# A change to a kernel

A Trainium2 kernel in Tile. Each change is traced through the code before it is run; then its result is given, and at the end why.

## The inputs

From the reference program:

~~~python
D_MODEL = 1024
BATCH = 1
SEQ = 256
DEPTH = 2
N_HEADS_A = 8
HEAD_DIM_A = 64
D_A = N_HEADS_A * HEAD_DIM_A
ATTN_PATTERNS = ((128, 1), (512, 4), (2048, 16))
ATTN_BLOCK = 128
NUM_BUCKETS = 32
MAX_DISTANCE = 2048
N_HEADS_M = 4
HEAD_DIM_M = 128
D_M = N_HEADS_M * HEAD_DIM_M
CONV_K = 4
MLSTM_CHUNK = 128
P_IN = 3 * D_A + 2 * D_M
D_FF = 2816
N_EXPERTS = 8
TOP_K = 2
D_FF_E = 3584
N_DENSE = (DEPTH + 1) // 2
N_MOE = DEPTH // 2
ALPHA = (2.0 * DEPTH) ** 0.25
BETA = (8.0 * DEPTH) ** -0.25
LN_EPS = 1e-5
kernel_name = "hybrid_dilated_attn_mlstm_moe_deepnorm"
_drawn_inputs = setup_inputs
def setup_inputs(seed: int = 0) -> dict:
    key = jax.random.key(seed)
    ks = jax.random.split(key, 24)
    nrm = lambda k, shape, scale: jax.random.normal(k, shape, jnp.float32) * scale
    b_if = jnp.concatenate([nrm(ks[10], (DEPTH, N_HEADS_M), 0.1),
                            3.0 + 3.0 * jax.random.uniform(ks[11], (DEPTH, N_HEADS_M), jnp.float32)], axis=-1)
    return {
        "x": nrm(ks[0], (BATCH, SEQ, D_MODEL), 1.0),
        "rel_bias": nrm(ks[1], (NUM_BUCKETS, N_HEADS_A), 0.2),
        "w_in": nrm(ks[2], (DEPTH, D_MODEL, P_IN), D_MODEL ** -0.5),
        "w_gate": nrm(ks[3], (DEPTH, D_MODEL, 2 * D_MODEL), D_MODEL ** -0.5),
        "b_gate": nrm(ks[4], (DEPTH, 2 * D_MODEL), 0.02),
        "conv_w": nrm(ks[5], (DEPTH, CONV_K, D_M), CONV_K ** -0.5),
        "conv_b": nrm(ks[6], (DEPTH, D_M), 0.02),
        "w_qk_m": nrm(ks[7], (DEPTH, 2, N_HEADS_M, HEAD_DIM_M, HEAD_DIM_M), HEAD_DIM_M ** -0.5),
        "w_v_m": nrm(ks[8], (DEPTH, N_HEADS_M, HEAD_DIM_M, HEAD_DIM_M), HEAD_DIM_M ** -0.5),
        "w_if": nrm(ks[9], (DEPTH, 3 * D_M, 2 * N_HEADS_M), (3 * D_M) ** -0.5),
        "b_if": b_if,
        "m_norm_g": 1.0 + nrm(ks[12], (DEPTH, D_M), 0.02),
        "w_br_a": nrm(ks[13], (DEPTH, D_A, D_MODEL), D_A ** -0.5),
        "w_br_m": nrm(ks[14], (DEPTH, D_M, D_MODEL), D_M ** -0.5),
        "w_o": nrm(ks[15], (DEPTH, D_MODEL, D_MODEL), BETA * D_MODEL ** -0.5),
        "ln_g": 1.0 + nrm(ks[16], (DEPTH, 2, D_MODEL), 0.02),
        "ln_b": nrm(ks[17], (DEPTH, 2, D_MODEL), 0.02),
        "ffn_w13": nrm(ks[18], (N_DENSE, D_MODEL, 2 * D_FF), D_MODEL ** -0.5),
        "ffn_w2": nrm(ks[19], (N_DENSE, D_FF, D_MODEL), BETA * D_FF ** -0.5),
        "router_w": nrm(ks[20], (N_MOE, D_MODEL, N_EXPERTS), D_MODEL ** -0.5),
        "router_b": nrm(ks[21], (N_MOE, N_EXPERTS), 0.01),
        "exp_w13": nrm(ks[22], (N_MOE, N_EXPERTS, D_MODEL, 2 * D_FF_E), D_MODEL ** -0.5),
        "exp_w2": nrm(ks[23], (N_MOE, N_EXPERTS, D_FF_E, D_MODEL), BETA * D_FF_E ** -0.5),
    }
def setup_inputs(seed=0):
    import zlib
    import numpy as np
    out = dict(_drawn_inputs(seed))
    spreads = {}
    factors = {'rel_bias': 3.534, 'b_gate': 8.0, 'conv_b': 4.588, 'm_norm_g': 8.0, 'router_b': 22.345}
    for name, (base, spread) in spreads.items():
        noise = np.random.default_rng([zlib.crc32(name.encode()), seed]).standard_normal(out[name].shape)
        drawn = base * np.exp(spread * noise) if base else spread * noise
        out[name] = __import__('jax').numpy.asarray(drawn.astype(out[name].dtype))
    for name, factor in factors.items():
        out[name] = (out[name] * factor).astype(out[name].dtype)
    return out
~~~

## The kernel

This version passes the check below. Parts that the changes do not touch are left out, as marked.

~~~python
import math
from contextlib import ExitStack, nullcontext
import concourse.bass as bass
import concourse.tile as tile
from concourse import mybir
from concourse._compat import with_exitstack
F32 = mybir.dt.float32
BF16 = mybir.dt.bfloat16
F32R = mybir.dt.float32r
I32 = mybir.dt.int32
U32 = mybir.dt.uint32
AF = mybir.ActivationFunctionType
ALU = mybir.AluOpType
PSUM = mybir.MemoryType.PSUM if hasattr(mybir, "MemoryType") else bass.MemoryType.PSUM
P = 128
S = 256
D = 1024
DEPTH = 2
HA = 8
HM = 4
D_A = 512
D_M = 512
D_FF = 2816
E = 8
D_FE = 3584
CONV_K = 4
ALPHA = (2.0 * DEPTH) ** 0.25
EPS = 1e-5
KD = D // P
NB = 32
MAX_DISTANCE = 2048
NEG = -1.0e30
ROW = 512
NREL = 384
_PARAMS = [
# ... lines 36 to 38 left out
G = 32
NG = 3
CAP = G * NG
SECTIONS = ((0, 512), (2048, 384))
RING = ("ring",) * 4 + ("part",) * 6 + ("XL", "XH") + ("more",) * 2
class Stream:
    def __init__(self, tc, part_pool, part_bufs):
        self.tc, self.nc, self.behind = tc, tc.nc, None
        self.part_pool, self.part_bufs = part_pool, part_bufs
        self.pieces, self.parts = [], []
        self.raw, self.ready = {}, {}
        self.places, self.used = {}, {}
        self.loaded = self.split = self.taken = 0
        self.whole_i = -1
    def place(self, name, pool, tag, n, bufs=1):
        self.places[name] = (pool, tag, n, bufs)
        self.used[name] = 0
    def add(self, src, views, place="ring"):
        for n, v in enumerate(views):
            self.parts.append((len(self.pieces), v, n == len(views) - 1))
        self.pieces.append((src, place))
    def pump(self):
        while self.loaded < len(self.pieces):
            i = self.loaded
            src, place = self.pieces[i]
            if place not in self.places:
                return
            pool, tag, n, bufs = self.places[place]
            if self.used[place] == bufs:
                return
            self.used[place] += 1
            t = pool.tile([P, n], F32, name="w_raw", tag=tag, bufs=bufs)
# ... lines 71 to 75 left out
    def split_to(self, n):
        while self.split < min(n, len(self.parts)):
# ... lines 78 to 83 left out
            both = self.part_pool.tile([P, 2] + shape[1:], F32R, name="w_part", tag="w_part", bufs=self.part_bufs)
# ... lines 85 to 90 left out
            if last:
                self.done(i)
    def done(self, i):
        del self.raw[i]
        self.used[self.pieces[i][1]] -= 1
        self.pump()
    def whole(self):
        self.pump()
        self.whole_i = i = max(self.whole_i + 1, self.parts[-1][0] + 1 if self.parts else 0)
        return i, self.raw[i]
    def take(self, n):
        i = self.taken
        self.split_to(i + self.part_bufs)
        self.taken += n
        return [self.ready.pop(j) for j in range(i, i + n)]
    def get(self):
        return self.take(1)[0]
def cols_views(n, w):
    return [lambda r, i=i: r[:, :, i * w:(i + 1) * w] for i in range(n)]
def rows_views(n, h):
    return [lambda r, i=i: r[:, i * h:(i + 1) * h, :] for i in range(n)]
@with_exitstack
def hybrid_trunk_kernel(ctx: ExitStack, tc: tile.TileContext, *aps):
# ... lines 114 to 117 left out
    const = ctx.enter_context(tc.tile_pool(name="const", bufs=1))
    keep = ctx.enter_context(tc.tile_pool(name="keep", bufs=1))
    rawp = ctx.enter_context(tc.tile_pool(name="rawp", bufs=1))
    partp = ctx.enter_context(tc.tile_pool(name="partp", bufs=1))
    small = ctx.enter_context(tc.tile_pool(name="small", bufs=2))
    dram = ctx.enter_context(tc.tile_pool(name="dram", bufs=1, space=bass.MemoryType.DRAM))
    ps_es = ExitStack()
    ps = ps_es.enter_context(tc.tile_pool(name="ps", bufs=1, space=bass.MemoryType.PSUM))
    def bank(tag, shape, name):
        return ps.tile(shape, F32, name=name, tag=tag, bufs={"mm": 4, "at": 2, "ml": 2}[tag])
    x = keep.tile([P, 2, D], F32, name="x")
    cst = const.tile([P, 768], F32, name="cst")
# ... lines 130 to 139 left out
    RAW, PART = 4, 6
    st = Stream(tc, partp, PART)
    st.place("ring", rawp, "w_raw", 2048, RAW)
    def kview(w, c0, n):
        return w[:, c0:c0 + n].rearrange("(k p) f -> p k f", p=P)
    def rview(w, r0, n):
        return w[r0:r0 + n, :].rearrange("(k p) f -> p k f", p=P)
    def quarter(w, c0, views):
        for k0 in (0, 512):
            st.add(w[k0:k0 + 512, c0:c0 + 512].rearrange("(k p) f -> p k f", p=P), views)
    for l in range(DEPTH):
        w_in = a["w_in"][l]
        if l == 0:
            for k0 in range(0, D, 256):
                st.add(w_in[k0:k0 + 256, 1024:1536].rearrange("(k p) f -> p k f", p=P), rows_views(1, 2))
        else:
            quarter(w_in, 1024, rows_views(2, 2))
        for c0 in (1536, 0, 512, 2048):
# ... lines 158 to 160 left out
        for c0 in (0, 512):
            st.add(kview(a["w_br_a"][l], c0, 512), cols_views(2, 256))
            st.add(kview(a["w_br_m"][l], c0, 512), cols_views(2, 256))
        for r0 in range(0, D, 256):
            st.add(rview(a["w_o"][l], r0, 256), rows_views(2, 1))
        if l == 0:
            for c0 in (0, D_FF):
                st.add(kview(a["ffn_w13"][0], c0, 256), rows_views(2, 4))
            for c0 in range(256, D_FF, 512):
                quarter(a["ffn_w13"][0], c0, cols_views(2, 256))
                quarter(a["ffn_w13"][0], D_FF + c0, cols_views(2, 256))
            for r0 in range(0, D_FF, 256):
                st.add(rview(a["ffn_w2"][0], r0, 256), rows_views(2, 1))
    def add_experts(s):
        count = 0
        def to_ring(src):
            nonlocal count
            s.add(src, (), RING[count % len(RING)])
            count += 1
        for e in range(E):
            w13, w2 = a["exp_w13"][0, e], a["exp_w2"][0, e]
            for c0, w in SECTIONS:
                for u in range(2):
                    for k in range(KD):
                        to_ring(w13[k * P:(k + 1) * P, u * D_FE + c0:u * D_FE + c0 + 4 * w].unsqueeze(1))
            for r0 in range(0, D_FE, 256):
# ... lines 187 to 190 left out
    biasp = bias_es.enter_context(tc.tile_pool(name="biasp", bufs=1))
    bias0 = biasp.tile([P, HA, P], F32, name="bias0")
    bias1 = biasp.tile([P, HA, S], F32, name="bias1")
    rows = biasp.tile([80, P], F32, name="rows")
    nc.gpsimd.dma_start(rows[0:32], a["conv_w"].rearrange("l k (c p) -> (l k c) p", p=P))
    nc.gpsimd.dma_start(rows[32:40], a["conv_b"].rearrange("l (c p) -> (l c) p", p=P))
    nc.gpsimd.dma_start(rows[40:48], a["m_norm_g"].rearrange("l (c p) -> (l c) p", p=P))
    nc.gpsimd.dma_start(rows[48:80], a["b_gate"].rearrange("l (c p) -> (l c) p", p=P))
    nc.gpsimd.dma_start(cst[:, 128:768], a["cst"][:, 128:768])
    bif = biasp.tile([36, DEPTH], F32, name="bif")
    nc.gpsimd.dma_start(bif[0:4], a["b_if"][:, 0:4].rearrange("l h -> h l"))
    nc.gpsimd.dma_start(bif[32:36], a["b_if"][:, 4:8].rearrange("l h -> h l"))
    rb8 = const.tile([P, E], F32, name="rb8")
    rw = const.tile([P, KD, E], F32, name="rw")
    relb = biasp.tile([NB, HA], F32, name="relb")
    nc.gpsimd.dma_start(relb, a["rel_bias"])
    half_m = const.tile([P, 8], F32, name="half_m")
    nc.vector.memset(half_m, -0.5)
    sel4 = biasp.tile([4, HM, P], F32, name="sel4")
    nc.vector.tensor_scalar(sel4, ident[0:4, 0:4].unsqueeze(2).to_broadcast([4, HM, P]), -1.0, None, op0=ALU.mult)
    def rstd_of(var, n):
        ve = small.tile([P, 8], F32, name="ve", tag="ve")
        nc.vector.tensor_scalar(ve[:, :n], var, EPS, None, op0=ALU.add)
        rs = small.tile([P, 8], F32, name="rs", tag="rs")
        nc.gpsimd.tensor_tensor(rs[:, :n], ve[:, :n], half_m[:, :n], op=ALU.pow)
        return rs
    def new_xt():
        return (keep.tile([P, KD, S], F32R, name="xh", tag="XH"), keep.tile([P, KD, S], F32R, name="xl", tag="XL"))
    def transpose_x(xt, tt, j):
        pt = bank("at", [P, 4, P], "pt")
        for i in range(4):
            d = 4 * j + i
            nc.tensor.transpose(pt[:, i, :], x[:, tt, d * P:(d + 1) * P], ident)
        h, *l = (t[:, 4 * j:4 * j + 4, tt * P:(tt + 1) * P] for t in xt)
        nc.scalar.activation(h, pt, AF.Copy)
        if l:
            st.behind = nc.vector.tensor_sub(l[0], pt, h.bitcast(F32)).ins
    def load_ln(l, i, pool, tags=("lng", "lnb")):
        g = pool.tile([P, D], F32, name="lng", tag=tags[0], bufs=1)
        b = pool.tile([P, D], F32, name="lnb", tag=tags[1], bufs=1)
        for t, w in ((g, a["ln_g"]), (b, a["ln_b"])):
            src = w[l, i:i + 1, :]
            nc.gpsimd.dma_start(t, bass.AP(tensor=src.tensor, offset=src.offset, ap=[[0, P], [1, D]]))
        return g, b
    def norm_tile(tt, gb, acc=None, done=None):
        hs = [slice(h * 512, (h + 1) * 512) for h in range(2)]
        bs = small.tile([P, 2, 6], F32, name="bs", tag="bs")
        for h in range(2):
            xt = x[:, tt, hs[h]]
            if acc is not None:
                nc.vector.scalar_tensor_tensor(xt, xt, ALPHA, acc[h], op0=ALU.mult, op1=ALU.add)
            nc.vector.bn_stats(bs[:, h, :], xt)
        mv = small.tile([P, 2], F32, name="mv", tag="mv")
        nc.vector.bn_aggr(mv, bs)
        rs = rstd_of(mv[:, 1:2], 1)
        for h in range(2):
            xt = x[:, tt, hs[h]]
            nc.vector.scalar_tensor_tensor(xt, xt, mv[:, 0:1], gb[0][:, hs[h]], op0=ALU.subtract, op1=ALU.mult)
        for h in range(2):
            xt = x[:, tt, hs[h]]
            nc.vector.scalar_tensor_tensor(xt, xt, rs[:, 0:1], gb[1][:, hs[h]], op0=ALU.mult, op1=ALU.add)
            done(tt, h)
    def mm3(ps_ap, lh, ll, rh, rl, start, stop, **kw):
        nc.tensor.matmul(ps_ap, lh, rh, start=start, stop=False, **kw)
        nc.tensor.matmul(ps_ap, lh, rl, start=False, stop=False, **kw)
        nc.tensor.matmul(ps_ap, ll, rh, start=False, stop=stop, **kw)
    def w_cols(xt):
        pts = [bank("mm", [P, 2, S], "mm") for _ in range(2)]
        for q in range(2):
            for b in range(2):
# ... lines 261 to 269 left out
        return pts
    def row_block(acc, tt, lh, ll, part, start, stop):
        ts_ = slice(tt * P, (tt + 1) * P)
        hi, lo = part
        for h in range(2):
            hs = slice(h * 512, (h + 1) * 512)
            mm3(acc[h], lh[:, ts_], ll[:, ts_], hi[:, 0, hs], lo[:, 0, hs], start, stop)
    TAIL = 3
    def rows_product(lh, ll, n):
        acc = [[bank("mm", [P, 512], "mm") for _ in range(2)] for _ in range(2)]
        for k in range(n - TAIL):
            part = st.get()
            for tt in range(2):
                row_block(acc[tt], tt, lh[:, k, :], ll[:, k, :], part, k == 0, False)
        parts = st.take(TAIL)
        for tt in range(2):
            for i, part in enumerate(parts):
                k = n - TAIL + i
                row_block(acc[tt], tt, lh[:, k, :], ll[:, k, :], part, False, k == n - 1)
        return acc
    def post_norm(acc, gb, route=False):
        if route:
            new = (keep.tile([P, KD, S], F32, name="xt", tag="XH"),)
        else:
            new = new_xt()
        with tc.high_priority():
            for tt in range(2):
                norm_tile(tt, gb, acc[tt], lambda t, h: transpose_x(new, t, h))
            if route:
                for tt in range(2):
                    route_tile(tt, new[0])
        return new
    xt = new_xt()
    for tt in range(2):
        for h in range(2):
            transpose_x(xt, tt, h)
    col = biasp.tile([P, 80], F32, name="col")
    def channel_vectors():
        colp = bank("at", [P, 80], "colp")
        nc.tensor.transpose(colp, rows, ident[0:80, 0:80])
        nc.vector.tensor_copy(col, colp)
    def c_conv_w(l, k, c):
        i = (l * CONV_K + k) * 4 + c
        return col[:, i:i + 1]
    def c_conv_b(l, c):
        return col[:, 32 + l * 4 + c:33 + l * 4 + c]
    def c_norm(l, c):
        return col[:, 40 + l * 4 + c:41 + l * 4 + c]
    def c_gate(l, c):
        return col[:, 48 + l * 16 + c:49 + l * 16 + c]
    def relative_bias(mp):
        t = mp.tile([NB, 3, NREL], F32, name="relt", tag="gT")
        oh, logc, relr = t[:, 0, :], t[0:HA, 1, :], t[0:HA, 2, :]
        nc.gpsimd.dma_start(oh, a["oh"])
        nc.gpsimd.dma_start(logc, a["cst"][0:HA, 768:768 + NREL])
        row = dram.tile([HA, NREL], F32, name="rel_row")
        rel = dram.tile([HA, P * ROW], F32, name="rel")
        pb = bank("ml", [HA, NREL], "pb")
        nc.tensor.matmul(pb, relb, oh, start=True, stop=True)
        nc.vector.tensor_add(relr, pb, logc)
        nc.gpsimd.dma_start(row, relr)
        src = bass.AP(tensor=row.tensor, offset=row.offset, ap=[[0, P], [NREL, HA], [1, NREL - 1]])
        dst = bass.AP(tensor=rel.tensor, offset=rel.offset, ap=[[ROW + 1, P], [P * ROW, HA], [1, NREL - 1]])
        nc.gpsimd.dma_start(dst, src)
        rv = rel.rearrange("h (p j) -> p h j", p=P)
        nc.gpsimd.dma_start(bias0, rv[:, :, 255:255 + P])
        nc.gpsimd.dma_start(bias1, rv[:, :, 127:127 + S])
    tri_b = const.tile([P, P], BF16, name="tri_b")
    ones_b = const.tile([P, P], BF16, name="ones_b")
    def router_weights():
        src = a["router_b"]
        nc.gpsimd.dma_start(rb8, bass.AP(tensor=src.tensor, offset=src.offset, ap=[[0, P], [1, E]]))
        nc.gpsimd.dma_start(rw, a["router_w"][0].rearrange("(k p) e -> p k e", p=P))
        nc.vector.tensor_copy(tri_b, tri_lt)
        nc.vector.memset(ones_b, 1.0)
    gate = const.tile([P, 2, E], F32, name="gate")
    posm = const.tile([P, 2, E], F32, name="posm")
    sel = const.tile([P, 2, E], BF16, name="sel")
    cnti = const.tile([P, 1], I32, name="cnti")
    def route_tile(tt, xt):
        ts_ = slice(tt * P, (tt + 1) * P)
        pl = bank("ml", [P, E], "lg")
        for k in range(KD):
            nc.tensor.matmul(pl, xt[:, k, ts_], rw[:, k, :], start=(k == 0), stop=(k == KD - 1))
        r = small.tile([P, 8, 8], F32, name="route", tag="route")
        lg, mx, ixf, w, s1, s2 = (r[:, i, :] for i in range(6))
        ix = small.tile([P, 8], U32, name="ix8", tag="ix8")
        nc.vector.tensor_add(lg, pl, rb8)
        nc.vector.max(mx, lg)
        nc.vector.max_index(ix, mx, lg)
        nc.vector.tensor_copy(ixf, ix)
        nc.vector.tensor_scalar(s1, iota[:, 0:E], ixf[:, 0:1], None, op0=ALU.is_equal)
        nc.vector.tensor_scalar(s2, iota[:, 0:E], ixf[:, 1:2], None, op0=ALU.is_equal)
        nc.vector.tensor_add(sel[:, tt, :], s1, s2)
        pp = bank("ml", [P, 2, E], "pos")
        if tt == 0:
            nc.tensor.matmul(pp[:, 0, :], tri_b, sel[:, 0, :], start=True, stop=True)
        else:
            nc.tensor.matmul(pp[:, 0, :], ones_b, sel[:, 0, :], start=True, stop=False)
            nc.tensor.matmul(pp[:, 0, :], tri_b, sel[:, 1, :], start=False, stop=True)
            nc.tensor.matmul(pp[:, 1, :], ones_b, sel[:, 0, :], start=True, stop=False)
            nc.tensor.matmul(pp[:, 1, :], ones_b, sel[:, 1, :], start=False, stop=True)
        nc.vector.scalar_tensor_tensor(posm[:, tt, :], pp[:, 0, :], 1.0, sel[:, tt, :], op0=ALU.add, op1=ALU.mult)
        nc.vector.tensor_scalar(posm[:, tt, :], posm[:, tt, :], -1.0, None, op0=ALU.add)
        if tt:
            cnt = small.tile([P, 1], F32, name="cnt", tag="cnt")
            nc.vector.tensor_reduce(cnt, pp[:, 1, :], mybir.AxisListType.X, ALU.max)
            nc.vector.tensor_copy(cnti, cnt)
        nc.vector.tensor_sub(w[:, 2:3], mx[:, 1:2], mx[:, 0:1])
        nc.scalar.activation(w[:, 1:2], w[:, 2:3], AF.Exp)
        nc.vector.tensor_scalar(w[:, 3:4], w[:, 1:2], 1.0, None, op0=ALU.add)
        nc.vector.reciprocal(w[:, 0:1], w[:, 3:4])
        nc.vector.tensor_mul(w[:, 1:2], w[:, 1:2], w[:, 0:1])
        nc.vector.tensor_scalar(s2, s2, w[:, 1:2], None, op0=ALU.mult)
        nc.vector.scalar_tensor_tensor(gate[:, tt, :], s1, w[:, 0:1], s2, op0=ALU.mult, op1=ALU.add)
    def mixer(l, xt):
        es = ExitStack()
        mp = es.enter_context(tc.tile_pool(name=f"mix{l}", bufs=1, reuse_waits="tile"))
        sc = es.enter_context(tc.tile_pool(name=f"mixs{l}", bufs=2, reuse_waits="tile"))
        wqk = mp.tile([P, 2 * HM, P], F32, name="wqk")
        nc.gpsimd.dma_start(wqk, a["w_qk_m"][l].rearrange("j h d e -> d (j h) e"))
        wvm = mp.tile([P, HM, P], F32, name="wvm")
        nc.gpsimd.dma_start(wvm, a["w_v_m"][l].rearrange("h d e -> d h e"))
        wifs = mp.tile([P, 12, 8], F32, name="wifs")
        nc.gpsimd.dma_start(wifs, a["w_if"][l].rearrange("(c p) g -> p c g", p=P))
        wif = mp.tile([P, 12, 36], F32, name="wif")
        xm = mp.tile([P, HM, S], F32, name="xm")
        xc = mp.tile([P, HM, S], F32, name="xc")
        qT = mp.tile([P, 4, S], F32, name="qT")
        kT = mp.tile([P, 4, S], F32, name="kT")
        v = mp.tile([P, 2, D_A], F32, name="v")
        zT = mp.tile([P, HM, S], F32, name="zT")
        gT = mp.tile([P, 16, S], F32, name="gT")
        mq = mp.tile([P, HM, S], F32, name="mq")
        mk = mp.tile([P, HM, S], F32, name="mk")
        mv_ = mp.tile([P, HM, S], F32, name="mv_")
        mqkv = (mq, mk, mv_)
        vn = mp.tile([P, 2, HM, P + 1], F32, name="vn")
        ya = []
        def attention():
            ee, et = {}, {}
            def scores(i):
                mx = sc.tile([P, 4], F32, name="mx", tag="mx")
                sm = sc.tile([P, 4], F32, name="sm", tag="sm")
                for j in range(2):
                    h = 2 * i + j
                    hs = slice(64 * j, 64 * j + 64)
                    pt = bank("at", [P, 3 * P], "qk")
                    nc.tensor.matmul(pt[:, 0:P], qT[hs, i, 0:P], kT[hs, i, 0:P], start=True, stop=True)
                    nc.tensor.matmul(pt[:, P:], qT[hs, i, P:], kT[hs, i, :], start=True, stop=True)
                    e = ee[h] = sc.tile([P, 3 * P], F32, name="ee", tag="ee", bufs=2)
                    nc.vector.tensor_tensor_reduce(e[:, 0:P], pt[:, 0:P], bias0[:, h, :], 1.0, -3.0e38, ALU.add,
                                                   ALU.max, mx[:, 2 * j:2 * j + 1])
                    nc.vector.tensor_tensor_reduce(e[:, P:], pt[:, P:], bias1[:, h, :], 1.0, -3.0e38, ALU.add,
                                                   ALU.max, mx[:, 2 * j + 1:2 * j + 2])
                nm = sc.tile([P, 4], F32, name="nm", tag="nm")
                nc.vector.tensor_scalar(nm, mx, -1.0, None, op0=ALU.mult)
                for j in range(2):
                    e = ee[2 * i + j]
# ... lines 429 to 432 left out
                ri = sc.tile([P, 4], F32, name="ri", tag="ri")
# ... lines 434 to 439 left out
            def turn(i):
                for j in range(2):
                    e = ee.pop(2 * i + j)
                    pt = bank("at", [P, 3 * P], "eT")
                    for b in range(3):
                        nc.tensor.transpose(pt[:, b * P:(b + 1) * P], e[:, b * P:(b + 1) * P], ident)
                    t = et[2 * i + j] = sc.tile([P, 3 * P], F32, name="et", tag="et", bufs=2)
                    nc.vector.tensor_copy(t, pt)
            def values(i):
                if not ya:
                    ya.append(mp.tile([P, 4, S], F32R, name="yah", tag="wqk"))
                    ya.append(mp.tile([P, 4, S], F32R, name="yal", tag="xc"))
# ... lines 452 to 468 left out
        def mlstm():
# ... lines 470 to 509 left out
            rw4 = sc.tile([36, 5, S], F32, name="rw4", tag="rw4", bufs=1)
# ... lines 511 to 522 left out
            lfn = sc.tile([P, 2, 4], F32, name="lfn", tag="lfn", bufs=1)
# ... lines 524 to 543 left out
            gn = sc.tile([P, 2, 4], F32, name="gn", tag="gn", bufs=1)
            em = sc.tile([P, 2, 4], F32, name="em", tag="em", bufs=1)
# ... lines 546 to 548 left out
            st6 = sc.tile([P, 2 * HM, 6], F32, name="st6", tag="st6", bufs=1)
            mv = sc.tile([P, 2 * HM, 2], F32, name="mvm", tag="mvm", bufs=1)
            dd = {}
            yield
            def weights(h):
# ... lines 554 to 558 left out
                w = sc.tile([P, 3 * P], F32, name="wd", tag="wd")
# ... lines 560 to 564 left out
                d = dd[h] = sc.tile([P, 3 * P], F32, name="dd", tag="dd")
                nc.vector.scalar_tensor_tensor(d, psc, float(P) ** -0.5, w, op0=ALU.mult, op1=ALU.mult)
            def sums(h):
# ... lines 568 to 572 left out
                de = sc.tile([P, 2], F32, name="de", tag="de")
# ... lines 574 to 610 left out
        mg, ag = mlstm(), attention()
        def step(g):
            next(g, None)
# ... lines 614 to 648 left out
        for _ in ag:
            pass
        for _ in mg:
            pass
        gb = load_ln(l, 0, mp, ("qT", "kT"))
        ym = (mp.tile([P, HM, S], F32R, name="ymh", tag="v"), mp.tile([P, HM, S], F32R, name="yml", tag="mk"))
# ... lines 655 to 659 left out
        for c in range(2):
            for br, y in ((0, ya), (1, ym)):
                for b in range(2):
# ... lines 663 to 671 left out
                    if br == 0:
                        nc.vector.tensor_mul(t, pt, gsl)
                    else:
                        nc.vector.tensor_mul(gsl, pt, gsl)
                        nc.vector.tensor_add(t, t, gsl)
                        h = mgd[0][:, f0:f0 + 2, :]
                        nc.scalar.activation(h, t, AF.Copy)
                        nc.vector.tensor_sub(mgd[1][:, f0:f0 + 2, :], t, h.bitcast(F32))
        new = post_norm(rows_product(mgd[0], mgd[1], KD), gb, l == DEPTH - 1)
        es.close()
        return new
    def dense_ffn(l, xt):
        with tc.tile_pool(name="ffn", bufs=1, reuse_waits="tile") as fp, tc.tile_pool(name="ffns", bufs=2, reuse_waits="tile") as fs_:
            gb = load_ln(l, 1, fp)
            router_weights()
            nf = D_FF // P
            hh = fp.tile([P, nf, S], F32R, name="hh")
            hl = fp.tile([P, nf, S], F32R, name="hl")
            parts = st.take(4)
            for tt in range(2):
                ts_ = slice(tt * P, (tt + 1) * P)
                pag = bank("mm", [P, 2, S], "mm")
                for u in range(2):
                    for k in range(KD):
                        hi, lo = parts[2 * u + k // 4]
                        mm3(pag[:, u, :], xt[0][:, k, ts_], xt[1][:, k, ts_], hi[:, k % 4, :], lo[:, k % 4, :],
                            k == 0, k == KD - 1)
                sa = fs_.tile([P, S], F32, name="sr", tag="sr")
                nc.scalar.activation(sa, pag[:, 0, :], AF.Silu)
                nc.vector.tensor_mul(sa, sa, pag[:, 1, :])
                pt = bank("at", [P, 2, P], "hT")
                for b in range(2):
                    nc.tensor.transpose(pt[:, b, :], sa[:, b * P:(b + 1) * P], ident)
                nc.scalar.activation(hh[:, 0:2, ts_], pt, AF.Copy)
                nc.vector.tensor_sub(hl[:, 0:2, ts_], pt, hh[:, 0:2, ts_].bitcast(F32))
            for i in range(2, nf, 4):
                pa = w_cols(xt)
                sas = []
                for b in range(2):
                    sa = fs_.tile([P, 2, S], F32, name="sa", tag="sa", bufs=4)
# ... lines 712 to 714 left out
                for b in range(2):
# ... lines 716 to 719 left out
                    nc.vector.tensor_sub(hl[:, o, :], sa, hh[:, o, :].bitcast(F32))
            new = post_norm(rows_product(hh, hl, nf), gb)
        return new
    def experts(l, xt):
        es = ExitStack()
        ep = es.enter_context(tc.tile_pool(name="exp", bufs=1, reuse_waits="tile"))
        e2 = es.enter_context(tc.tile_pool(name="exps", bufs=2, reuse_waits="tile"))
        pe = es.enter_context(tc.tile_pool(name="pe", bufs=1, space=bass.MemoryType.PSUM, reuse_waits="tile"))
        gb = load_ln(l, 1, ep)
        def side(i, shape, name):
            return pe.tile(shape, F32, name=name, tag=("even", "odd")[i % 2])
        def aux(shape, name):
            return pe.tile(shape, F32, name=name, tag="aux", bufs=2)
        xh = ep.tile([P, 2, D], F32R, name="xnh")
        xl = ep.tile([P, 2, D], F32R, name="xnl")
        for tt in range(2):
            nc.scalar.activation(xh[:, tt], x[:, tt], AF.Copy)
            nc.vector.tensor_sub(xl[:, tt], x[:, tt], xh[:, tt].bitcast(F32))
        st.place("part", partp, "w_part", 2 * D, PART)
        st.place("XL", keep, "XL", 2 * D)
# ... lines 740 to 742 left out
        BATCHES = {0: (2, P), 2: (3, CAP), 5: (3, CAP)}
        def one_pass(s, base):
            pm = posm
            if base:
                pm = ep.tile([P, 2, E], F32, name="posb")
                nc.vector.tensor_scalar(pm, posm, float(-base), None, op0=ALU.add)
            hot = {}
            def one_hot(e):
                n, w = BATCHES[e]
                t = e2.tile([P, 2, n, w], F32R, name="oneh", tag="oneh")
                for tt in range(2):
                    nc.vector.tensor_tensor(t[:, tt], iota[:, 0:w].unsqueeze(1).to_broadcast([P, n, w]),
                                            pm[:, tt, e:e + n].unsqueeze(2).to_broadcast([P, n, w]), op=ALU.is_equal)
                hot[e] = t
            def gather(e):
                n, w = BATCHES[e]
                t = e2.tile([P, KD, n, w], F32, name="xe", tag="xe")
                for k in range(KD):
                    pt = aux([P, n, w], "xe")
                    ds_ = slice(k * P, (k + 1) * P)
                    for tt in range(2):
                        for i, src in enumerate((xh, xl)):
                            nc.tensor.matmul(pt, src[:, tt, ds_], hot[e][:, tt], start=(tt == 0 and i == 0),
                                             stop=(tt == 1 and i == 1))
                    if k % 2:
                        nc.scalar.activation(t[:, k], pt, AF.Copy)
                    else:
                        nc.vector.tensor_copy(t[:, k], pt)
                return t
            def turned_hot(e):
                o = e2.tile([P, 2, NG, 4, G], F32, name="hot4", tag="hot4", bufs=1)
                for tt in range(2):
                    for g in range(NG):
                        nc.vector.tensor_tensor(o[:, tt, g], iota[:, g * G:(g + 1) * G].unsqueeze(1).to_broadcast([P, 4, G]),
                                                pm[:, tt, e:e + 1].unsqueeze(2).to_broadcast([P, 4, G]), op=ALU.is_equal)
                t = e2.tile([P, NG, S], F32, name="oneT", tag="oneT", bufs=1)
                for g0, n in ((0, 2), (2, 1)):
                    pt = aux([P, 2, S], "oT")
                    for g in range(n):
                        for tt in range(2):
                            nc.tensor.transpose(pt[:, g, tt * P:(tt + 1) * P],
                                                o[:, tt, g0 + g].rearrange("p a b -> p (a b)"), ident)
                    nc.scalar.activation(t[:, g0:g0 + n], pt[:, 0:n], AF.Copy)
                return t
            def scatter(e, i, y, oneT):
                big, one = side(i, [P, NG, 2, 256], "sc"), aux([P, 2, 256], "sc1")
                for tt in range(2):
                    for g in range(NG):
                        for b in range(4):
                            o = big[:, b, tt] if b < NG else one[:, tt]
                            rows_ = slice(b * G, (b + 1) * G)
                            nc.tensor.matmul(o, oneT[rows_, g, tt * P:(tt + 1) * P], y[rows_, g], start=(g == 0),
                                             stop=(g == NG - 1), skip_group_check=True)
                for tt in range(2):
                    for b in range(4):
                        o = big[:, b, tt] if b < NG else one[:, tt]
                        xt_ = x[:, tt, b * 256:(b + 1) * 256]
                        nc.vector.scalar_tensor_tensor(xt_, o, gate[:, tt, e:e + 1], xt_, op0=ALU.mult, op1=ALU.add)
            def turn(hT, ht, sec):
                c0, w = SECTIONS[sec]
                n = w // P
                for g in range(NG):
                    pt = aux([P, 4, 4, G], "hT")
                    for i in range(n):
                        nc.tensor.transpose(pt[:, i].rearrange("p c t -> p (c t)"), ht[:, g, i * P:(i + 1) * P], ident)
                    dst = hT[:, c0 // P:c0 // P + 4 * n, g * G:(g + 1) * G].rearrange("p (c i) t -> p i c t", i=n)
                    nc.scalar.activation(dst, pt[:, 0:n], AF.Copy)
            with tc.high_priority():
                one_hot(0)
            xe = gather(0)
            if not base:
                nc.scalar.activation(x, x, AF.Copy, scale=ALPHA)
            todo = []
            def run_todo():
                for f in todo:
                    f()
                todo.clear()
            n_side = 0
            for e in range(E):
                if e in BATCHES:
                    cur, first_e = xe, e
                hT = e2.tile([P, D_FE // P, CAP], F32, name="hT", tag="hT", bufs=1)
                for sec, (c0, w) in enumerate(SECTIONS):
                    ht = e2.tile([P, NG, 512], F32, name="ht", tag="ht", bufs=1)
                    for u in range(2):
                        pt = side(n_side, [P, NG, 512], "ag")
                        n_side += 1
                        for k in range(KD):
                            i, piece = s.whole()
                            for g in range(NG):
                                for c in range(4):
                                    nc.tensor.matmul(pt[c * G:(c + 1) * G, g, 0:w],
                                                     cur[:, k, e - first_e, g * G:(g + 1) * G],
                                                     piece[:, 0, c * w:(c + 1) * w], start=(k == 0),
                                                     stop=(k == KD - 1), skip_group_check=True)
                            s.done(i)
                            if k == 2:
                                run_todo()
                        for g in range(NG):
                            if u == 0:
                                nc.scalar.activation(ht[:, g, 0:w], pt[:, g, 0:w], AF.Silu)
                            else:
                                nc.vector.tensor_mul(ht[:, g, 0:w], ht[:, g, 0:w], pt[:, g, 0:w])
                    todo.append(lambda hT=hT, ht=ht, sec=sec: turn(hT, ht, sec))
                if e + 1 in BATCHES:
                    one_hot(e + 1)
                    xe = gather(e + 1)
                oneT = turned_hot(e)
                acc = side(n_side, [P, NG, 512], "ye")
                nf = D_FE // P
                for f in range(0, nf, 2):
                    i, piece = s.whole()
                    for j in range(2):
                        for g in range(NG):
                            for b in range(4):
                                nc.tensor.matmul(acc[b * G:(b + 1) * G, g, 0:256], hT[:, f + j, g * G:(g + 1) * G],
                                                 piece[:, j, b * 256:(b + 1) * 256], start=(f + j == 0),
                                                 stop=(f + j == nf - 1), skip_group_check=True)
                    s.done(i)
                    if f == 4:
                        run_todo()
                y = e2.tile([P, NG, 256], F32, name="y", tag="y", bufs=1)
                for g in range(NG):
                    if g == 1:
                        nc.vector.tensor_copy(y[:, g], acc[:, g, 0:256])
                    else:
                        nc.scalar.activation(y[:, g], acc[:, g, 0:256], AF.Copy)
                todo.append(lambda e=e, i=n_side, y=y, oneT=oneT: scatter(e, i, y, oneT))
                n_side += 1
            run_todo()
        one_pass(st, 0)
        over = nc.values_load(cnti[0:1, 0:1], min_val=0, max_val=S)
        for base in range(CAP, S, CAP):
            with tc.If(over > base):
                s2 = Stream(tc, partp, PART)
                s2.place("ring", rawp, "w_raw", 2 * D, RAW)
# ... lines 879 to 882 left out
                add_experts(s2)
                one_pass(s2, base)
        for tt in range(2):
            norm_tile(tt, gb, None, lambda t, h: nc.sync.dma_start(
                out[0, t * P:(t + 1) * P, h * 512:(h + 1) * 512], x[:, t, h * 512:(h + 1) * 512]))
        es.close()
    xt = mixer(0, xt)
    xt = dense_ffn(0, xt)
    xt = mixer(1, xt)
    bias_es.close()
    ps_es.close()
    experts(1, xt)
def _constants():
    import numpy as np
    p = np.arange(P)
    c = np.zeros((P, 1152), np.float32)
    c[:, 0:128] = p[:, None] == p[None, :]
    c[:, 128:256] = p[:, None] <= p[None, :]
    c[:, 256:384] = 1.0
    c[:, 384:512] = p[:, None] < p[None, :]
    c[:, 512:640] = np.where(p[:, None] <= p[None, :], 0.0, NEG)
    c[:, 640:768] = p[None, :]
    dist = 255 - np.arange(NREL)
    d = np.maximum(dist, 0)
    n = (d <= 128).astype(int) + (d % 4 == 0) + (d % 16 == 0)
    n = np.where(dist >= 0, n, 0)
    c[:, 768:768 + NREL] = np.where(n > 0, np.log(np.maximum(n, 1)), NEG)[None, :]
    f = np.float32
    ex = NB // 2
    dm = np.maximum(d, ex).astype(f)
    lb = ex + (np.log(dm / f(ex)) / f(math.log(MAX_DISTANCE / ex)) * f(NB - ex)).astype(np.int32)
    bucket = np.where(d < ex, d, np.minimum(lb, NB - 1))
    oh = (np.arange(NB)[:, None] == bucket[None, :]).astype(np.float32)
    return c, oh
_OUTS = [((1, S, D), "float32")]
def kernel(**inputs):
    import numpy as _np
    import concourse.bacc as _bacc
    import concourse.tile as _tile
    from concourse import mybir as _mybir
    from concourse.bass_utils import run_bass_kernel_spmd as _run
    nc = _bacc.Bacc("TRN2", target_bir_lowering=False, num_devices=1)
    cst, oh = _constants()
    inputs = dict(inputs, cst=cst, oh=oh)
    arrays, args = {}, []
    for name in _PARAMS + ["cst", "oh"]:
        v = _np.ascontiguousarray(inputs[name])
        arrays[f"in_{name}_dram"] = v
        args.append(nc.dram_tensor(f"in_{name}_dram", v.shape, _mybir.dt.from_np(v.dtype), kind="ExternalInput").ap())
    for i, (shape, dtype) in enumerate(_OUTS):
        dt = _mybir.dt.from_np(_np.dtype(dtype))
        args.append(nc.dram_tensor(f"out_{i}_dram", shape, dt, kind="ExternalOutput").ap())
    with _tile.TileContext(nc, schedule_with_timeline_sim=True) as tc:
        hybrid_trunk_kernel(tc, *args)
    r = _run(nc, [arrays], core_ids=[0])
    got = tuple(r.results[0][f"out_{i}_dram"] for i in range(len(_OUTS)))
    return got[0]
~~~

## The check

Each version is built for the chip and then run in the instruction-level simulator with its race detector on. The run must end, and the outputs must be finite and agree with the reference within bounds. A version can fail by a data race, a semaphore race, a deadlock, NaN or inf, wrong values, a read of memory that it has not written, or a refusal by the build. The simulator fills memory that was never written with NaN and refuses most reads of bytes that still belong to an earlier tile. Tile gives a tile its slot at its first write; tiles of one tag take their slots in the order in which the code first writes them, while other ready work may be reordered; a deadlock over slots is found when the kernel is built.

## Change 1, to the kernel above

~~~diff
--- before.py
+++ after.py
@@ -11,6 +11,7 @@
 U32 = mybir.dt.uint32
 AF = mybir.ActivationFunctionType
 ALU = mybir.AluOpType
+PE = mybir.EngineType.PE
 PSUM = mybir.MemoryType.PSUM if hasattr(mybir, "MemoryType") else bass.MemoryType.PSUM
 P = 128
 S = 256
@@ -202,6 +203,7 @@
     nc.gpsimd.dma_start(bif[32:36], a["b_if"][:, 4:8].rearrange("l h -> h l"))
     rb8 = const.tile([P, E], F32, name="rb8")
     rw = const.tile([P, KD, E], F32, name="rw")
+    pow2 = const.tile([P, E], F32, name="pow2")
     relb = biasp.tile([NB, HA], F32, name="relb")
     nc.gpsimd.dma_start(relb, a["rel_bias"])
     half_m = const.tile([P, 8], F32, name="half_m")
@@ -342,10 +344,11 @@
         nc.gpsimd.dma_start(rw, a["router_w"][0].rearrange("(k p) e -> p k e", p=P))
         nc.vector.tensor_copy(tri_b, tri_lt)
         nc.vector.memset(ones_b, 1.0)
+        nc.gpsimd.dma_start(pow2, a["cst"][:, 1152:1160])
     gate = const.tile([P, 2, E], F32, name="gate")
     posm = const.tile([P, 2, E], F32, name="posm")
     sel = const.tile([P, 2, E], BF16, name="sel")
-    cnti = const.tile([P, 1], I32, name="cnti")
+    cnti = const.tile([P, 2], I32, name="cnti")
     def route_tile(tt, xt):
         ts_ = slice(tt * P, (tt + 1) * P)
         pl = bank("ml", [P, E], "lg")
@@ -372,8 +375,11 @@
         nc.vector.scalar_tensor_tensor(posm[:, tt, :], pp[:, 0, :], 1.0, sel[:, tt, :], op0=ALU.add, op1=ALU.mult)
         nc.vector.tensor_scalar(posm[:, tt, :], posm[:, tt, :], -1.0, None, op0=ALU.add)
         if tt:
-            cnt = small.tile([P, 1], F32, name="cnt", tag="cnt")
-            nc.vector.tensor_reduce(cnt, pp[:, 1, :], mybir.AxisListType.X, ALU.max)
+            cnt = small.tile([P, 2], F32, name="cnt", tag="cnt")
+            nc.vector.tensor_reduce(cnt[:, 0:1], pp[:, 1, :], mybir.AxisListType.X, ALU.max)
+            bits = small.tile([P, E], F32, name="bits", tag="bits")
+            nc.vector.scalar_tensor_tensor(bits, pp[:, 1, :], float(CAP - G), pow2, op0=ALU.is_gt, op1=ALU.mult)
+            nc.vector.tensor_reduce(cnt[:, 1:2], bits, mybir.AxisListType.X, ALU.add)
             nc.vector.tensor_copy(cnti, cnt)
         nc.vector.tensor_sub(w[:, 2:3], mx[:, 1:2], mx[:, 0:1])
         nc.scalar.activation(w[:, 1:2], w[:, 2:3], AF.Exp)
@@ -726,8 +732,11 @@
         e2 = es.enter_context(tc.tile_pool(name="exps", bufs=2, reuse_waits="tile"))
         pe = es.enter_context(tc.tile_pool(name="pe", bufs=1, space=bass.MemoryType.PSUM, reuse_waits="tile"))
         gb = load_ln(l, 1, ep)
-        def side(i, shape, name):
-            return pe.tile(shape, F32, name=name, tag=("even", "odd")[i % 2])
+        sides = [pe.tile([P, NG, 512], F32, name=f"side{i}") for i in range(2)]
+        for t in sides:
+            nc.vector.memset(t[:, NG - 1], 0.0)
+        def side(i):
+            return sides[i % 2]
         def aux(shape, name):
             return pe.tile(shape, F32, name=name, tag="aux", bufs=2)
         xh = ep.tile([P, 2, D], F32R, name="xnh")
@@ -785,7 +794,7 @@
                     nc.scalar.activation(t[:, g0:g0 + n], pt[:, 0:n], AF.Copy)
                 return t
             def scatter(e, i, y, oneT):
-                big, one = side(i, [P, NG, 2, 256], "sc"), aux([P, 2, 256], "sc1")
+                big, one = side(i).rearrange("p a (t b) -> p a t b", t=2), aux([P, 2, 256], "sc1")
                 for tt in range(2):
                     for g in range(NG):
                         for b in range(4):
@@ -817,6 +826,33 @@
                 for f in todo:
                     f()
                 todo.clear()
+            batches = 0
+            def batch(e, n, products, at):
+                nonlocal batches
+                batches += 1
+                pieces = [s.whole() for _ in range(n)]
+                if not base:
+                    index = {PE: (third >> e) & 1}
+                for k, (i, piece) in enumerate(pieces):
+                    for g in range(NG - 1):
+                        ins = products(g, k, piece)
+                        if not base and k == g == 0:
+                            with tc.issue_after(ins):
+                                tc.switch_hint(index, 2, f"third{batches}")
+                    if k == at:
+                        run_todo()
+                if base:
+                    for k, (i, piece) in enumerate(pieces):
+                        products(NG - 1, k, piece)
+                else:
+                    for arm in tc.Switch(index, 2, hint=f"third{batches}"):
+                        if arm:
+                            for k, (i, piece) in enumerate(pieces):
+                                products(NG - 1, k, piece)
+                for i, piece in pieces:
+                    s.done(i)
+            if not base:
+                third = nc.values_load(cnti[0:1, 1:2], engines=[PE], min_val=0, max_val=255)
             n_side = 0
             for e in range(E):
                 if e in BATCHES:
@@ -825,19 +861,16 @@
                 for sec, (c0, w) in enumerate(SECTIONS):
                     ht = e2.tile([P, NG, 512], F32, name="ht", tag="ht", bufs=1)
                     for u in range(2):
-                        pt = side(n_side, [P, NG, 512], "ag")
+                        pt = side(n_side)
                         n_side += 1
-                        for k in range(KD):
-                            i, piece = s.whole()
-                            for g in range(NG):
-                                for c in range(4):
-                                    nc.tensor.matmul(pt[c * G:(c + 1) * G, g, 0:w],
-                                                     cur[:, k, e - first_e, g * G:(g + 1) * G],
-                                                     piece[:, 0, c * w:(c + 1) * w], start=(k == 0),
-                                                     stop=(k == KD - 1), skip_group_check=True)
-                            s.done(i)
-                            if k == 2:
-                                run_todo()
+                        def products(g, k, piece):
+                            for c in range(4):
+                                mm = nc.tensor.matmul(pt[c * G:(c + 1) * G, g, 0:w],
+                                                 cur[:, k, e - first_e, g * G:(g + 1) * G],
+                                                 piece[:, 0, c * w:(c + 1) * w], start=(k == 0), stop=(k == KD - 1),
+                                                 skip_group_check=True)
+                            return mm.ins
+                        batch(e, KD, products, 2)
                         for g in range(NG):
                             if u == 0:
                                 nc.scalar.activation(ht[:, g, 0:w], pt[:, g, 0:w], AF.Silu)
@@ -848,19 +881,18 @@
                     one_hot(e + 1)
                     xe = gather(e + 1)
                 oneT = turned_hot(e)
-                acc = side(n_side, [P, NG, 512], "ye")
+                acc = side(n_side)
                 nf = D_FE // P
-                for f in range(0, nf, 2):
-                    i, piece = s.whole()
-                    for j in range(2):
-                        for g in range(NG):
+                for f0 in range(0, nf, nf // 2):
+                    def products(g, n, piece):
+                        for j in range(2):
+                            f = f0 + 2 * n + j
                             for b in range(4):
-                                nc.tensor.matmul(acc[b * G:(b + 1) * G, g, 0:256], hT[:, f + j, g * G:(g + 1) * G],
-                                                 piece[:, j, b * 256:(b + 1) * 256], start=(f + j == 0),
-                                                 stop=(f + j == nf - 1), skip_group_check=True)
-                    s.done(i)
-                    if f == 4:
-                        run_todo()
+                                mm = nc.tensor.matmul(acc[b * G:(b + 1) * G, g, 0:256], hT[:, f, g * G:(g + 1) * G],
+                                                 piece[:, j, b * 256:(b + 1) * 256], start=(f == 0),
+                                                 stop=(f == nf - 1), skip_group_check=True)
+                        return mm.ins
+                    batch(e, nf // 4, products, 2)
                 y = e2.tile([P, NG, 256], F32, name="y", tag="y", bufs=1)
                 for g in range(NG):
                     if g == 1:
@@ -895,13 +927,14 @@
 def _constants():
     import numpy as np
     p = np.arange(P)
-    c = np.zeros((P, 1152), np.float32)
+    c = np.zeros((P, 1160), np.float32)
     c[:, 0:128] = p[:, None] == p[None, :]
     c[:, 128:256] = p[:, None] <= p[None, :]
     c[:, 256:384] = 1.0
     c[:, 384:512] = p[:, None] < p[None, :]
     c[:, 512:640] = np.where(p[:, None] <= p[None, :], 0.0, NEG)
     c[:, 640:768] = p[None, :]
+    c[:, 1152:1160] = 2.0 ** np.arange(8)
     dist = 255 - np.arange(NREL)
     d = np.maximum(dist, 0)
     n = (d <= 128).astype(int) + (d % 4 == 0) + (d % 16 == 0)
~~~

### Trace

1. The hunks in diff order.
- `PE`: a new name, no buffer.
- `pow2`: a new `const` tile [128, 8] F32, filled in `router_weights` from `cst[:, 1152:1160]`.
- `cnti`: grows to [128, 2] I32.
- `route_tile`: `cnt` becomes [128, 2]; the new `bits` [128, 8] reads PSUM `pp[:, 1, :]` and `pow2`.
- `sides`: two long-lived PSUM tiles [128, 3, 512] replace tags "even" and "odd"; group 2 of each is memset to 0.
- `scatter`: `big` becomes a rearranged view of a side.
- `batch`: takes n raw pieces at once, runs groups 0 and 1, runs group 2 under `tc.Switch`, then calls `s.done`; `third` is loaded on PE.
- The w13 loop calls `batch` with n = 8; the w2 loop calls it twice with n = 7.
- `_constants`: 1160 columns, powers of two in the last 8.

2. Is `pow2` written before it is read? `router_weights()` runs in `dense_ffn(0, xt)`. The reader `route_tile` runs in `mixer(1, xt)`, later in the trace. The source columns 1152:1160 lie inside the widened `c`, and `768 + NREL = 1152` ends just before them. The order and the bounds hold.

3. The `bits` instruction has one PSUM tensor input (`pp[:, 1, :]`) and one SBUF input (`pow2`). The Trainium skill, "PSUM — Partial Sum Buffer", allows VectorE one tensor input from PSUM, so this is legal. `pp[:, 1, :]` is written only for `tt == 1`, and the read sits under `if tt:`. The threshold is `CAP - G` = 64. The sum is at most 255, exact in fp32, and matches `max_val=255`. Both columns of `cnt` are written before `tensor_copy(cnti, cnt)`. Its neighbours on VectorE use other tiles or are tracked by Tile.

4. PSUM space in `pe`: each side is 3 × 512 × 4 = 6144 bytes, 3 banks. Two sides and two `aux` slots give 3 + 3 + 2 = 8 banks, as before. `ps_es.close()` precedes `experts`. The memset writes F32 to PSUM from VectorE, a 4-byte dtype, legal. The view in `scatter` splits 512 into 2 × 256, the old shape [128, 3, 2, 256].

5. Do the raw pieces fit when a batch holds them all? `RING` has 4 + 6 + 2 + 2 = 14 entries. In `pump`, a piece loads only while `used[place] < bufs`, with "ring" at 4, "part" at 6 and "XL" at 1. Pieces load in order, so up to 14 consecutive pieces are resident. Pieces per expert: 2 × 2 × 8 = 32 for w13 and 3584 / 256 = 14 for w2, 46 in all.
- First batch: pieces 0 to 7 take ring ×4 and part ×4.
- Second batch: pieces 8 to 15 take part ×2, XL, XH, more ×2, ring ×2; `s.done(0..7)` has freed ring.
- Last batch: pieces 361 to 367, seven of them.
Any window of 8 in a cycle of 14 uses each place within its count, so `self.raw[i]` exists at each `s.whole()`. The placements of "XH" and "more" and the load in `pump` are left out (lines 71–75, 740–742, 879–882). Loads for a later batch wait on readers in an earlier batch only, which forms no slot cycle on the printed lines.

6. Accumulation order in w13. The old order was k, g, c; the new order runs g = 0, 1 for all k, then g = 2 for all k. Each group g is its own bank and each c its own quadrant. By the PSUM page, a first matmul clears bits for its bank and quadrant only, so `start=(k == 0)` of group 2 leaves groups 0 and 1 intact. The closures `products` are called inside the same loop trip, so `pt`, `w` and `f0` are current.

7. Accumulation in w2. `nf` = 28, `f0` takes 0 and 14, and each batch has 7 pieces. `f = f0 + 2n + j` runs 0 to 13, then 14 to 27, and 2 × 7 = 14 pieces match the stream. `start` falls at f = 0 and `stop` at f = 27. Both batches use the same bit e, so group 2 runs in both or in neither. Between them PE writes only the other groups' banks and `aux`.

8. Placement of `run_todo`. With `at` = 2 in w2, the `turn` of section 1 is traced after n = 2, that is f = 5. Section 0 covers `hT` rows 0 to 15, and section 1 covers rows 16 to 27. The first batch, including its group-2 arm, reads f ≤ 13, written by the earlier `turn`. Rows 16 and up are read in the second batch. `scatter(e)` runs in the first batch of expert e + 1: `acc` has side index 5e + 4 and that batch has 5e + 5, the opposite side. The next batch, 5e + 6, reuses the scatter's side after its VectorE reads, an order Tile tracks on the tile.

9. What is read when the arm is skipped? `Silu` and `tensor_mul` read `pt[:, 2, 0:w]`, and the copy to `y` reads `acc[:, 2, 0:256]`. For expert 0 these bytes come from `memset(t[:, NG - 1], 0.0)`, under the same tile name, so they are written and finite. Later they hold older products or `scatter` output for b = 2, also finite. `ht[:, 2]` is a product of such values, and `turn` places it in `hT` columns 64 to 95, read only by the skipped group 2. `y[:, 2]` is a plain copy of stale finite data, with no feedback that grows it.

10. Does stale `y[:, 2]` reach `x`? `scatter` multiplies `oneT[rows_, 2, ...]` by `y[rows_, 2]`. `oneT` group 2 is `iota[:, 64:96] == pm`. With a count of at most 64, positions are −1 or 0 to 63, so that group is all zero and adds 0 × finite = 0. A count of 65 gives position 64, sets bit e through `is_gt` 64, and the arm runs. The mean count is 256 × 2 / 8 = 64, so both arms are likely taken. In `scatter`, `start=(g == 0)` for tt = 1 clears the bank's bits after the tt = 0 group has finished, and data stay. Stale bits on bank 2 do no harm, since every group there opens with `start`.

11. Passes with `base` > 0 run group 2 without a switch, inside `tc.If(over > base)`. They use `sides`, created outside the block, and never touch `third`. The arm holds only PE matmuls and `index` names only PE. The Trainium skill does not say how `tc.Switch` or `tc.switch_hint` are scheduled or synchronized. The hint labels are unique within the base pass because `batches` counts 1 to 48. The `issue_after` edge points back to an earlier matmul, so the printed lines add no cycle.

12. Weighing. No printed line shows an unwritten read, a wrong index, a space excess or a slot cycle. The riskiest new access is the read of group 2 of a side when the arm is skipped. It is closed by `nc.vector.memset(t[:, NG - 1], 0.0)` and by the zero one-hot rows of step 10. The remaining doubt lies in the builder's handling of a PE-only switch with open accumulation groups around it, which the printed lines cannot settle. The version is expected to pass.

Verdict before the run: it passes the check (chance of passing: 66 in 100).

### Result

The version passed the check. It also gave the right result on a Trainium2 chip.

## Why change 1 passed

A near version read memory that it had not written, or went out of bounds:

~~~text
RuntimeError: Attempt to read data for psum tensor ag_6887 (id: 224) accessed memory that's potentially conflicting with
  - ag_6061 (line 736, id: 212)
  - ag_6334 (line 736, id: 217)
~~~

From that version to this one:

~~~diff
--- before.py
+++ after.py
@@ -733,6 +733,9 @@
         pe = es.enter_context(tc.tile_pool(name="pe", bufs=1, space=bass.MemoryType.PSUM, reuse_waits="tile"))
         gb = load_ln(l, 1, ep)
-        def side(i, shape, name):
-            return pe.tile(shape, F32, name=name, tag=("even", "odd")[i % 2])
+        sides = [pe.tile([P, NG, 512], F32, name=f"side{i}") for i in range(2)]
+        for t in sides:
+            nc.vector.memset(t[:, NG - 1], 0.0)
+        def side(i):
+            return sides[i % 2]
         def aux(shape, name):
             return pe.tile(shape, F32, name=name, tag="aux", bufs=2)
@@ -792,5 +795,5 @@
                 return t
             def scatter(e, i, y, oneT):
-                big, one = side(i, [P, NG, 2, 256], "sc"), aux([P, 2, 256], "sc1")
+                big, one = side(i).rearrange("p a (t b) -> p a t b", t=2), aux([P, 2, 256], "sc1")
                 for tt in range(2):
                     for g in range(NG):
@@ -859,5 +862,5 @@
                     ht = e2.tile([P, NG, 512], F32, name="ht", tag="ht", bufs=1)
                     for u in range(2):
-                        pt = side(n_side, [P, NG, 512], "ag")
+                        pt = side(n_side)
                         n_side += 1
                         def products(g, k, piece):
@@ -879,5 +882,5 @@
                     xe = gather(e + 1)
                 oneT = turned_hot(e)
-                acc = side(n_side, [P, NG, 512], "ye")
+                acc = side(n_side)
                 nf = D_FE // P
                 for f0 in range(0, nf, nf // 2):
~~~

The weakest place is the read of group 2 after a skipped arm. `nc.scalar.activation(ht[:, g, 0:w], pt[:, g, 0:w], AF.Silu)` runs for all three groups, but group 2 is written only under `if arm:`.

In the near version, each `side(n_side, [P, NG, 512], "ag")` was a fresh tile in tag "even" or "odd". With the arm skipped, its group 2 was never written under its own name. The deciding rule is the check's: most reads of bytes that still belong to an earlier tile are refused. The message fits this: `ag_6887` conflicts with `ag_6061` and `ag_6334`, likely earlier holders of the slot. It names no instruction; the reader is likely the `Silu` or the `tensor_mul`.

This version keeps two tiles, `sides`, for the whole of `experts`, so old bytes belong to the tile being read. `nc.vector.memset(t[:, NG - 1], 0.0)` covers the first reads, which on a skipped arm would otherwise find bytes that this tile had never written (not run). Stale values are multiplied by the all-zero `oneT` group 2 when the count is at most 64. In the kernel before the change, fresh tiles were safe because every group was written unconditionally.

The trace in hindsight. Step 9 decided it: skipped group 2 is read "under the same tile name", with step 10 keeping it out of `x`. Step 3's "`pp[:, 1, :]` is written only for `tt == 1`" holds; step 11's "1 to 48" holds too (8 × 6). Step 9's "`scatter` output for b = 2" holds. Step 5's "forms no slot cycle on the printed lines" was left open, since it rested on left-out placements of "XH" and "more". The pass and the chip run settle that doubt and step 11's, the PE-only `tc.Switch`, for these inputs.

To carry over. When writes to part of a tile move under a runtime branch while its readers stay unconditional, check who wrote those bytes under that tile's name on the skipped path, and that the stale values are finite and multiplied by zero before they reach the output.
